# A change to a kernel

A Trainium2 kernel in Tile for eight cores. Each change is traced through the code before it is run; then its result is given, and at the end why.

## The inputs

From the reference program:

~~~python
D_MODEL = 1024
BATCH = 1
SEQ = 1024
DEPTH = 1
D_PLE = 256
D_FF = 2816
NH_M = 4
DV_M = D_MODEL // 8
DK_M = DV_M // 2
CHUNK_M = 64
CONV_W = 4
NH_F = 8
DH_F = D_MODEL // 16
Q_BLOCK = 128
D_MIX = NH_M * DV_M + NH_F * DH_F
IN_SIZES = (2 * NH_M * DK_M, NH_M * DV_M, NH_M * DV_M, 2 * NH_M,
            NH_F * DH_F, NH_F * DH_F, NH_F * DH_F, NH_F)
N_IN = sum(IN_SIZES)
EPS = 1e-6
MLSTM_F_BIAS = 3.0
FOX_F_BIAS = 2.0
kernel_name = "hymba_mlstm_fox_macaron"
_drawn_inputs = setup_float32
def setup_float32(seed: int = 0) -> dict:
    key = jax.random.key(0)
    ks = jax.random.split(key, 24)
    f32 = jnp.float32
    def nrm(k, shape, fan_in):
        return jax.random.normal(k, shape, f32) * fan_in ** -0.5
    def gain(k, n):
        return 1.0 + 0.02 * jax.random.normal(k, (DEPTH, n), f32)
    b_gates = jnp.concatenate(
        [0.1 * jax.random.normal(ks[9], (DEPTH, NH_M), f32),
         MLSTM_F_BIAS + 0.1 * jax.random.normal(ks[10], (DEPTH, NH_M), f32)], axis=-1)
    return {
        "x": jax.random.normal(ks[0], (BATCH, SEQ, D_MODEL), f32),
        "p": jax.random.normal(ks[1], (DEPTH, BATCH, SEQ, D_PLE), f32),
        "ffn1_norm": gain(ks[2], D_MODEL),
        "ffn1_w_gate": nrm(ks[3], (DEPTH, D_MODEL, D_FF), D_MODEL),
        "ffn1_w_up": nrm(ks[4], (DEPTH, D_MODEL, D_FF), D_MODEL),
        "ffn1_w_down": nrm(ks[5], (DEPTH, D_FF, D_MODEL), D_FF),
        "mix_norm": gain(ks[6], D_MODEL),
        "w_in": nrm(ks[7], (DEPTH, D_MODEL, N_IN), D_MODEL),
        "conv_qk": nrm(ks[8], (DEPTH, CONV_W, 2 * NH_M * DK_M), CONV_W),
        "b_mlstm_gates": b_gates,
        "b_fox_f": FOX_F_BIAS + 0.1 * jax.random.normal(ks[11], (DEPTH, NH_F), f32),
        "mlstm_out_norm": gain(ks[12], NH_M * DV_M),
        "fox_out_norm": gain(ks[13], NH_F * DH_F),
        "w_out": nrm(ks[14], (DEPTH, D_MIX, D_MODEL), D_MIX),
        "ffn2_norm": gain(ks[15], D_MODEL),
        "ffn2_w_gate": nrm(ks[16], (DEPTH, D_MODEL, D_FF), D_MODEL),
        "ffn2_w_up": nrm(ks[17], (DEPTH, D_MODEL, D_FF), D_MODEL),
        "ffn2_w_down": nrm(ks[18], (DEPTH, D_FF, D_MODEL), D_FF),
        "ple_gate_norm": gain(ks[19], D_MODEL),
        "w_ple_gate": nrm(ks[20], (DEPTH, D_MODEL, D_MODEL), D_MODEL),
        "w_ple_proj": nrm(ks[21], (DEPTH, D_PLE, D_MODEL), D_PLE),
        "ple_proj_norm": gain(ks[22], D_MODEL),
        "final_norm": 1.0 + 0.02 * jax.random.normal(ks[23], (D_MODEL,), f32),
    }
def setup_float32(seed=0):
    import zlib
    import numpy as np
    out = dict(_drawn_inputs(seed))
    spreads = {}
    factors = {'ffn1_norm': 5.541,
     'mix_norm': 2.888,
     'mlstm_out_norm': 58.832,
     'fox_out_norm': 35.842,
     'ffn2_norm': 8.0,
     'ple_gate_norm': 64.0,
     'ple_proj_norm': 60.92,
     'final_norm': 8.47}
    for name, (base, spread) in spreads.items():
        noise = np.random.default_rng([zlib.crc32(name.encode()), seed]).standard_normal(out[name].shape)
        drawn = base * np.exp(spread * noise) if base else spread * noise
        out[name] = __import__('jax').numpy.asarray(drawn.astype(out[name].dtype))
    for name, factor in factors.items():
        out[name] = (out[name] * factor).astype(out[name].dtype)
    return out
def setup_inputs():
    return {k: jnp.asarray(v).astype(jnp.bfloat16) for k, v in setup_float32(0).items()}
~~~

## The kernel

This version passes the check below. Parts that the changes do not touch are left out, as marked.

~~~python
from contextlib import ExitStack
import concourse.bass as bass
from concourse import mybir
from concourse.libnrt import PhysicalAddress, get_dma_mask_from_physical, logical_to_physical_core_id
ACT = mybir.ActivationFunctionType
ALU = mybir.AluOpType
BF = mybir.dt.bfloat16
HF = mybir.dt.float16
F32 = mybir.dt.float32
AX = mybir.AxisListType
CHIP = [list(range(8))]
D = 1024
KT = D // 128
FF = 1408
FT = FF // 128
CHUNKS = ((0, 2), (2, 3), (5, 4), (9, 2))
EPS = 1e-6
NEG = -1.0e30
def input_shard_spec():
    eight = ("core_a", "core_b", "hbm")
    spec = {"fox_out_norm": (None, eight)}
    for f in ("ffn1", "ffn2"):
        spec[f + "_w_gate"] = (None, None, "hbm")
        spec[f + "_w_up"] = (None, None, "hbm")
        spec[f + "_w_down"] = (None, "hbm", None)
    return spec
def kernel(tc, ins, outs):
    nc = tc.nc
    with ExitStack() as ctx:
        ctx.enter_context(nc.allow_non_contiguous_dma(reason="small strided loads"))
        ctx.enter_context(nc.allow_low_precision("16-bit operands of fp32 accumulations"))
        Kernel(tc, nc, ins, outs[0], ctx).run()
class Kernel:
    def __init__(self, tc, nc, ins, out, ctx):
        self.tc, self.nc, self.ins, self.out = tc, nc, ins, out
        pool = lambda name, bufs: ctx.enter_context(tc.sbuf_pool(name=name, bufs=bufs))
        self.cst = pool("cst", 1)
        self.wts = pool("wts", 1)
        self.act = pool("act", 1)
        self.wk = pool("wk", 2)
        self.ps = ctx.enter_context(tc.psum_pool(name="ps", bufs=1))
    def bank(self, name, shape=(128, 512), dt=F32, tag="misc"):
        return self.ps.tile(list(shape), dt, name=name, tag=tag, bufs=2)
    def rstd(self, ssq, n, name, scale=1.0):
        nc = self.nc
        shape = list(ssq.shape)
        r = self.wk.tile(shape, F32, name=name, tag="rstd" + str(shape[1]))
        q = 1.0 / (scale * scale)
        nc.vector.tensor_scalar(out=r[:], in0=ssq, scalar1=q / n, scalar2=q * EPS, op0=ALU.mult, op1=ALU.add)
        nc.gpsimd.tensor_tensor(out=r[:], in0=r[:], in1=self.mhalf[:].broadcast_to(shape), op=ALU.pow)
        return r
    def row_rstd(self, h, name, hold=None):
        nc = self.nc
        if name == "nm1_r":
            sq = self.act.tile([128, D], BF, name=name + "_sq", tag="x1")
        else:
            sq = self.wk.tile([128, D], BF, name=name + "_sq", tag="sq", bufs=1)
        own = "N" if name == "nm1_r" else ""
        ssq = self.wk.tile([128, 2], F32, name=name + "_ssq", tag="ssq" + own)
# ... lines 60 to 62 left out
        r = self.wk.tile([128, 1], F32, name=name, tag="rstd1" + own)
        i = nc.vector.scalar_tensor_tensor(out=r[:], in0=ssq[:, 0:1], scalar=D * EPS, in1=ssq[:, 1:2], op0=ALU.add, op1=ALU.add)
        if hold:
            self.after(i, hold)
        nc.gpsimd.tensor_tensor(out=r[:], in0=r[:], in1=self.mhalf[:], op=ALU.pow)
        return r
    def norm_T(self, h, gT, name, lat=2.0, hold=None, tag="misc"):
        nc = self.nc
        r = self.row_rstd(h, name + "_r", hold)
        dr = self.wk.tile([128, 128], HF, name=name + "_d", tag="diagN" if name == "nm1" else "diag")
        nc.vector.tensor_scalar(out=dr[:], in0=self.ident[:], scalar1=r[:], scalar2=D**0.5, op0=ALU.mult, op1=ALU.mult)
        yield 0.0, lat
        uT = self.act.tile([128, KT, 128], HF, name=name + "_T", tag="uTN" if name == "nm1" else "uT", bufs=1 if name == "nm1" else 2)
        g = gT[:].unsqueeze(2).broadcast_to([128, KT, 128])
        for n in range(2):
            pt = self.bank(name + "p", (128, 4, 128), tag=tag)
            for k in range(4):
                kk = n * 4 + k
                nc.tensor.matmul(pt[:, k, :], h[:, kk * 128 : (kk + 1) * 128], dr[:], start=True, stop=True)
            m = 4 - 2 * n
            self.mark[name] = nc.vector.tensor_tensor(out=uT[:, n * 4 : n * 4 + m, :], in0=pt[:, 0:m, :], in1=g[:, n * 4 : n * 4 + m, :], op=ALU.mult)
            for k in range(m, 4):
                nc.scalar.mul(uT[:, n * 4 + k, :], pt[:, k, :], gT[:, n * 4 + k : n * 4 + k + 1])
        yield 0.6, 0.8
        return uT
    def after(self, later, earlier):
        later, earlier = (getattr(i, "ins", i) for i in (later, earlier))
        info = mybir.DependencyInfo(mybir.DependencyClass.NoSync, mybir.DependencyReason.SCHED_ONLY)
        self.tc.add_manual_dep(later, earlier.name, info, reason="issue order")
    def pair_send(self, dst, src):
        tc = self.tc
        with tc.collective(replica_groups=CHIP, shared_outs=[dst], sems=1, alternate_barrier_sems=True) as cc:
            for arm in tc.SwitchCoreId([mybir.EngineType.Pool], n=128):
                me = int(arm)
                pa = PhysicalAddress.from_phys(me ^ 1)
                mask = get_dma_mask_from_physical(me, me ^ 1)
                cc.remote_dma(dst, src, remote_sem=cc.sems[0], pid=pa.pnc, routing_id=pa.rid, dma_engine_mask=mask)
            cc.wait_inc(cc.sems[0], 16, acquire=[dst], expected_ns=2500)
    def gather(self, cc, sem, every, o):
        for arm in self.tc.SwitchCoreId([mybir.EngineType.Pool], n=128):
            rank = arm.logical % 8
            core = lambda r: logical_to_physical_core_id(arm.logical - rank + r)
            masks = [get_dma_mask_from_physical(core(r), core(0)) for r in range(1, 8)]
            if rank:
                root = PhysicalAddress.from_phys(core(0))
                cc.remote_dma(every[:, rank, :], o[:], remote_sem=sem, pid=root.pnc, routing_id=root.rid, dma_engine_mask=masks[rank - 1])
            else:
                cc.wait_entry_barrier(synchronizes=[])
                cc.wait_inc(sem, sum(m.bit_count() for m in masks), acquire=[every[:]], expected_ns=1500)
    def spread(self, dst, src, **pattern):
        tc = self.tc
        with tc.collective(replica_groups=CHIP, shared_outs=[dst], sems=1) as cc:
            inc = cc.remote_dma_broadcast_einops(dst, src, remote_sem=cc.sems[0], **pattern)
            cc.wait_inc(cc.sems[0], inc, acquire=[dst])
    def constants(self):
        nc = self.nc
        c = self.cst
        self.ident = c.tile([128, 128], HF, name="ident")
        nc.gpsimd.memset(self.ident[:], 1.0)
        nc.gpsimd.affine_select(out=self.ident[:], in_=self.ident[:], pattern=[[-1, 128]], compare_op=ALU.is_equal, fill=0.0, base=0, channel_multiplier=1)
        self.identq = c.tile([128, 128], HF, name="identq")
        nc.vector.tensor_scalar_mul(self.identq[:], self.ident[:], 1.0 / 16)
        self.mhalf = c.tile([128, 1], F32, name="mhalf")
        nc.gpsimd.memset(self.mhalf[:], -0.5)
        self.identb = c.tile([128, 128], BF, name="identb")
        nc.vector.tensor_copy(self.identb[:], self.ident[:])
        self.maskq = c.tile([128, 128], BF, name="maskq")
        nc.gpsimd.memset(self.maskq[:], 0.0)
        nc.gpsimd.affine_select(out=self.maskq[:], in_=self.maskq[:], pattern=[[-1, 128]], compare_op=ALU.is_ge, fill=NEG, base=0, channel_multiplier=1)
        self.maskT = c.tile([128, 4, 128], BF, name="maskT")
        nc.gpsimd.memset(self.maskT[:], 0.0)
        nc.gpsimd.affine_select(out=self.maskT[:], in_=self.maskT[:], pattern=[[0, 4], [1, 128]], compare_op=ALU.is_ge, fill=NEG, base=0, channel_multiplier=-1)
        self.neg8 = c.tile([128, 128], HF, name="neg8")
        nc.gpsimd.memset(self.neg8[:], -8.0)
    def core_constants(self):
        nc, ins, c = self.nc, self.ins, self.cst
        pid_f = c.tile([68, 1], F32, name="pidf")
        pid_h = c.tile([68, 1], F32, name="pidh")
        iota = c.tile([68, 16], F32, name="iota")
        nc.gpsimd.iota(iota[:], [[1, 16]], base=0, channel_multiplier=0, allow_small_or_imprecise_dtypes=True)
        tab = nc.dram_tensor("pid_tab", [68, 16], F32, kind="Internal")
        nc.sync.dma_start(out=tab[:, :], in_=iota[:])
        nc.sync.dma_start(out=pid_f[:], in_=tab[:, bass.ds(self.pid, 1)])
        nc.sync.dma_start(out=pid_h[:], in_=tab[:, bass.ds(self.pid // 2, 1)])
        row = c.tile([68, 1], F32, name="rowi")
        nc.gpsimd.iota(row[:], [[1, 1]], base=0, channel_multiplier=1, allow_small_or_imprecise_dtypes=True)
        self.sel = c.tile([68, 2, 4], HF, name="sel")
        for n, cols in enumerate((((pid_h, 0, 1.0), (pid_h, 32, 1.0), (pid_h, 64, 1.0), (pid_f, 4, -1.0)), ((pid_h, 0, 1.0), (pid_h, 0, -1.0), (pid_h, 0, -1.0), (pid_f, 4, -1.0)))):
            for i, (pidt, base, value) in enumerate(cols):
                t = self.sel[:, n, i : i + 1]
                nc.vector.tensor_scalar(out=t, in0=row[:], scalar1=-float(base), scalar2=pidt[:], op0=ALU.add, op1=ALU.is_equal)
                if value != 1.0:
                    nc.vector.tensor_scalar_mul(t, t, value)
        self.selC = c.tile([68, 128], HF, name="selC")
        nc.vector.tensor_scalar_mul(self.selC[:], self.sel[:, 0, 3:4].broadcast_to([68, 128]), 8.0)
        self.selG = c.tile([68, 2, 128], HF, name="selG")
        for n in range(2):
            nc.vector.tensor_scalar_mul(self.selG[:, n, :], self.sel[:, n, 2:3].broadcast_to([68, 128]), -1.0)
        conv = c.tile([128, 2, 4], BF, name="conv")
        nc.gpsimd.memset(conv[0:64, :, :], 0.0)
        src = ins["conv_qk"][0].rearrange("w c -> c w")
        h64 = (self.pid // 2) * 64
        nc.sync.dma_start(out=conv[64:128, 0, :], in_=src[bass.ds(h64, 64), :])
        nc.sync.dma_start(out=conv[64:128, 1, :], in_=src[bass.ds(h64 + 256, 64), :])
        convf = c.tile([128, 2, 4], F32, name="convf")
        nc.vector.tensor_copy(convf[:], conv[:])
        self.taps = c.tile([128, 2, 4, 128], BF, name="taps")
        nc.gpsimd.memset(self.taps[:], 0.0)
        for a in range(2):
            for j in range(4):
                nc.vector.tensor_scalar_mul(self.taps[64:128, a, j, a * 64 : a * 64 + 64], self.ident[64:128, 64:128], convf[64:128, a, j : j + 1])
        b = c.tile([36, 1], BF, name="gb")
        nc.gpsimd.memset(b[:], 0.0)
        bm, bf = ins["b_mlstm_gates"], ins["b_fox_f"]
        nc.sync.dma_start(out=b[0:4, :], in_=bm[:, 4:8].rearrange("o c -> c o"))
        nc.sync.dma_start(out=b[4:12, :], in_=bf[:, :].rearrange("o c -> c o"))
        nc.sync.dma_start(out=b[32:36, :], in_=bm[:, 0:4].rearrange("o c -> c o"))
        self.gbias = c.tile([36, 1], F32, name="gbias")
        nc.vector.tensor_copy(self.gbias[:], b[:])
        self.gm = c.tile([128, 512], BF, name="gm")
        self.gf = c.tile([128, 64], BF, name="gf")
    def gain(self, src, tag):
        g = self.cst.tile([128, D], BF, name="g_" + tag, tag="g_" + tag)
        self.nc.sync.dma_start(out=g[:], in_=src.partition_broadcast(128))
        return g
    def gain_T(self, name):
        b = self.cst.tile([128, KT], BF, name="gTb_" + name)
        self.nc.sync.dma_start(out=b[:], in_=self.ins[name][0].rearrange("(k p) -> p k", p=128))
        g = self.cst.tile([128, KT], F32, name="gT_" + name)
        self.nc.gpsimd.tensor_copy(g[:], b[:])
        return g
    def load(self, tag, src, shape, after=None):
        t = self.wts.tile(list(shape), BF, name=tag, tag=tag)
        n = -(-shape[1] * shape[2] // 2048)
        step = shape[1] // n
        for o in range(0, shape[1], step):
            e = min(o + step, shape[1])
            self.paced(self.nc.sync.dma_start(out=t[:, o:e, :], in_=src[:, o:e, :]), after)
        return t
    def paced(self, inst, after=None):
        inst = getattr(inst, "ins", inst)
        dep = mybir.DependencyInfo(mybir.DependencyClass.Sync, mybir.DependencyReason.DATA)
        if self.pace and len(self.bulk) >= 2:
            self.tc.add_manual_dep(inst, self.bulk[-2].name, dep, reason="paced load")
        if after is not None:
            self.tc.add_manual_dep(inst, getattr(after, "ins", after).name, dep, reason="load after exchange")
        self.bulk.append(inst)
    def ffn_load(self, f, after=(None,) * 4, extra=None):
        ins = self.ins
        wg, wu, wd = ins[f + "_w_gate"][0], ins[f + "_w_up"][0], ins[f + "_w_down"][0]
        w = {}
        for c, (j0, nj) in enumerate(CHUNKS):
            o, n = j0 * 128, nj * 128
            for nm, src in (("g", wg), ("u", wu)):
                w[nm, c] = self.load(f"w{nm}{c}", src[:, o : o + n].rearrange("(k p) c -> p k c", p=128), (128, KT, n), after[c])
            w["d", c] = self.load(f"wd{c}", wd[o : o + n, :].rearrange("(j p) c -> p j c", p=128), (128, nj, D), after[c])
            if c == 0 and extra:
                extra()
        return w
    def win_load(self):
        nc = self.nc
        src = self.ins["w_in"][0]
        rows = lambda ap: ap.rearrange("(k p) c -> p k c", p=128)
        h = self.hbm
        self.wgate = self.wts.tile([128, KT, 36], BF, name="wgate")
        nc.gpsimd.memset(self.wgate[:], 0.0)
        for o, n, at in ((1540, 4, 0), (3080, 8, 4), (1536, 4, 32)):
            nc.sync.dma_start(out=self.wgate[:, :, at : at + n], in_=rows(src[:, o : o + n]))
# ... lines 231 to 238 left out
        nc.sync.dma_start(out=self.gf[:], in_=self.ins["fox_out_norm"][0].partition_broadcast(128))
    def halves(self, nm, tags, after=None):
        src = self.ins[nm][0]
        return [self.load(tags[n], src[:, n * 512 : (n + 1) * 512].rearrange("(k p) c -> p k c", p=128), (128, KT, 512), after) for n in range(2)]
    def ffn(self, f, w, uT, hold=()):
        nc = self.nc
        pd = [self.ps.tile([128, 512], F32, name=f"{f}pd{n}", tag=f"pd{n}", bufs=1) for n in range(2)]
        def chunk(j):
            c = next(i for i, (o, n) in enumerate(CHUNKS) if o <= j < o + n)
            return c, j - CHUNKS[c][0]
        def down(j, act):
            c, jj = chunk(j)
            for n in range(2):
                nc.tensor.matmul(pd[n][:], act[:], w["d", c][:, jj, n * 512 : (n + 1) * 512], start=(j == 0), stop=(j == FT - 1))
        prev = []
        for j in range(FT):
            c, jj = chunk(j)
            pg = self.bank(f"{f}pg", (128, 2, 128), tag="pg")
            for half, nm in enumerate("gu"):
                for k in range(KT):
                    nc.tensor.matmul(pg[:, half, :], w[nm, c][:, k, jj * 128 : (jj + 1) * 128], uT[:, k, :], start=(k == 0), stop=(k == KT - 1))
            if len(prev) == 2:
                down(*prev.pop(0))
            t = self.wk.tile([128, 128], F32, name=f"{f}t", tag="fft")
            nc.scalar.activation(t[:], pg[:, 0, :], ACT.Tanh, scale=0.5)
            s = self.wk.tile([128, 128], F32, name=f"{f}s", tag="ffs", bufs=1)
            i = nc.vector.scalar_tensor_tensor(out=s[:], in0=t[:], scalar=1.0, in1=pg[:, 0, :], op0=ALU.add, op1=ALU.mult)
            for first, mark in hold:
                if j >= first:
                    self.after(i, self.mark[mark])
            a = self.wk.tile([128, 128], HF, name=f"{f}a", tag="ffa", bufs=3)
            nc.vector.scalar_tensor_tensor(out=a[:], in0=s[:], scalar=1.0 / 32, in1=pg[:, 1, :], op0=ALU.mult, op1=ALU.mult)
            prev.append((j, a))
            yield 1.6, 0.0, 1
        for p in prev:
            down(*p)
        return pd
    def ffn_reduce(self, f, pd, h_in, h):
        nc = self.nc
        send = self.act.tile([128, D], HF, name=f + "send", tag="send")
        recv = self.act.tile([128, D], HF, name=f + "recv", tag="recv")
        nc.vector.tensor_scalar_mul(send[:, 0:512], pd[0][:], 8.0)
        nc.scalar.mul(send[:, 512:1024], pd[1][:], 8.0)
        self.pair_send(recv[:], send[:])
        for n in range(2):
            sl = slice(n * 512, (n + 1) * 512)
            nc.vector.scalar_tensor_tensor(out=h[:, sl], in0=pd[n][:], scalar=8.0, in1=h_in[:, sl], op0=ALU.mult, op1=ALU.add)
        yield 0.4, 3.5
        for n in range(2):
            sl = slice(n * 512, (n + 1) * 512)
            self.mark[f] = nc.vector.tensor_tensor(out=h[:, sl], in0=h[:, sl], in1=recv[:, sl], op=ALU.add)
    def project(self, ph, uT, tag):
# ... lines 291 to 294 left out
        ab = a.tile([12, 128], F32, name="ab", tag="abka")
        gl = a.tile([36, 128], F32, name="gl")
        nc.vector.tensor_scalar(out=gl[:], in0=pgt[:], scalar1=self.gbias[:], scalar2=None, op0=ALU.add)
        send = a.tile([128, 8, 192], HF, name="zsend", tag="zsend")
        recv = a.tile([128, 8, 192], HF, name="zrecv", tag=f"zrecv{ph}")
# ... lines 300 to 303 left out
        dst = send[0:64, :, 0:128].rearrange("p (t two) c -> p t two c", two=2)
# ... lines 305 to 313 left out
        dst = send[64:128, :, 0:128].rearrange("p (t hh two) c -> p t hh two c", t=2, two=2)
# ... lines 315 to 322 left out
        gp = a.tile([68, 2, 128], HF, name="gp")
        nc.vector.tensor_copy(gp[:, 0, :], gr[:])
        nc.vector.tensor_tensor(out=gp[:, 1, :], in0=gr[:], in1=gp[:, 0, :], op=ALU.subtract)
        gall = a.tile([68, 8, 2, 128], HF, name="gall", tag="gall")
# ... lines 327 to 330 left out
        src = pn[:].rearrange("p (s c) -> p s c", s=8)
        sent = nc.scalar.copy(send[:, :, 128:192], src)
        with self.tc.collective(replica_groups=CHIP, shared_outs=[gall[:], recv[:]], sems=1) as cc:
            inc = cc.remote_dma_broadcast_einops(gall[:].rearrange("p s a c -> p s (a c)"), gp[:].rearrange("p a c -> p (a c)"), remote_sem=cc.sems[0], repeat="R p c -> S p R c")
            inc += cc.remote_dma_broadcast_einops(recv[:], send[:], remote_sem=cc.sems[0], rearrange="R p S c -> S p R c")
            cc.wait_inc(cc.sems[0], inc, acquire=[gall[:], recv[:]])
        yield 1.8, 0.0
        po = self.bank("pzo", tag=tag)
        for k in range(KT):
            nc.tensor.matmul(po[:], uT[:, k, :], self.win["o"][:, k, :], start=(k == 0), stop=(k == KT - 1))
        t = self.wk.tile([128, 512], F32, name="to", tag="w512")
        i = nc.scalar.activation(t[:], po[:], ACT.Tanh, scale=0.5)
        self.after(i, sent)
        go = a.tile([128, 512], HF, name="go", tag=f"go{ph}")
# ... lines 345 to 350 left out
    def gates(self, ph, gall):
# ... lines 352 to 354 left out
        ends = a.tile([68, 4], F32, name="ends")
        nc.vector.tensor_tensor(out=ends[:], in0=g[:, :, 0, 127], in1=g[:, :, 1, 127], op=ALU.add)
        O = self.O
        nc.vector.tensor_tensor_scan(O[:, b0 + 1 : b0 + 5], ends[:], self.zer[0:68, :], O[:, b0 : b0 + 1], ALU.add, ALU.add)
        oh = a.tile([68, 2, 4], HF, name="oh")
        nc.vector.tensor_copy(oh[:, 0, :], O[:, b0 : b0 + 4])
        self.mark["oh", ph] = nc.vector.tensor_tensor(out=oh[:, 1, :], in0=O[:, b0 : b0 + 4], in1=oh[:, 0, :], op=ALU.subtract)
        def select(out, pairs):
            for i, (l, r) in enumerate(pairs):
                nc.tensor.matmul(out, l, r, start=(i == 0), stop=(i == len(pairs) - 1))
# ... lines 365 to 376 left out
        E = a.tile([128, 4, 128], F32, name="E", tag="E")
# ... lines 378 to 384 left out
        cb = a.tile([128, 512], F32, name="cb", tag=f"cb{ph}")
# ... lines 386 to 391 left out
    def conv(self, ph, recv):
# ... lines 393 to 407 left out
        th = self.wk.tile([128, 512], F32, name="th", tag="w512")
        pf = pcv[:].rearrange("p j c -> p (j c)")
        nc.scalar.activation(th[:], pf, ACT.Tanh, scale=0.5)
        qm = a.tile([64, 512], BF, name="qm")
        km = a.tile([64, 512], BF, name="km")
# ... lines 413 to 418 left out
    def mlstm(self, ph, recv, qm, km, E, sendY):
        nc, a = self.nc, self.act
        b0 = ph * 4
        F, W, G = (self.col[:, b0 : b0 + 4, i] for i in range(3))
        negR = self.negR
        ex = a.tile([128, 4, 4], F32, name="ex")
# ... lines 425 to 430 left out
        va = a.tile([128, 4, 65], HF, name="va")
# ... lines 432 to 437 left out
        ka = a.tile([128, 4, 64], BF, name="ka", tag="abka")
# ... lines 439 to 443 left out
        PT = a.tile([128, 512], BF, name="PT")
# ... lines 445 to 465 left out
        num = a.tile([128, 4, 65], F32, name="num")
# ... lines 467 to 471 left out
        den = a.tile([128, 4], F32, name="den")
# ... lines 473 to 475 left out
        h = a.tile([128, 4, 64], F32, name="hm", tag="hm")
        nc.vector.tensor_tensor(out=h[:], in0=num[:, :, 0:64], in1=den[:].unsqueeze(2).broadcast_to([128, 4, 64]), op=ALU.mult)
        sq = a.tile([128, 4, 64], HF, name="hsq", tag="hsq")
        nc.vector.scalar_tensor_tensor(out=sq[:], in0=h[:], scalar=1.0 / 128, in1=h[:], op0=ALU.mult, op1=ALU.mult)
        ssq = a.tile([128, 4, 1], F32, name="hssq")
        nc.vector.tensor_reduce(ssq[:, :, 0], sq[:], AX.X, ALU.add)
        two = lambda ap, c: ap.unsqueeze(2).broadcast_to([128, 4, 2, c])
# ... lines 483 to 487 left out
    def fox(self, ph, recv, sendY):
# ... lines 489 to 493 left out
        mp = a.tile([128, 4, 2], F32, name="mp")
        dg = a.tile([128, 4, 128], HF, name="dg")
        for i in range(4):
            for part in range(ph + 1):
                nb = i + 1 if part == ph else 4
                S = self.bank("S", tag="s1")
# ... lines 500 to 504 left out
                junk = self.wk.tile([128, 512], BF, name="junk", tag="junk", bufs=1)
# ... lines 506 to 516 left out
        P = a.tile([128, 3328], HF, name="P", tag="P")
        for j in range(n_all):
            i0 = max(0, j - b0)
            w = (4 - i0) * 128
            S = self.bank("ST", tag="s1")
# ... lines 522 to 535 left out
        rs = a.tile([128, 4], F32, name="rs")
        nc.vector.reciprocal(rs[:], po[:, :, 64])
        o = a.tile([128, 4, 64], F32, name="of", tag="hm")
        nc.vector.tensor_tensor(out=o[:], in0=po[:, :, 0:64], in1=rs[:].unsqueeze(2).broadcast_to([128, 4, 64]), op=ALU.mult)
        sq = a.tile([128, 4, 64], HF, name="osq", tag="hsq")
        nc.vector.scalar_tensor_tensor(out=sq[:], in0=o[:], scalar=1.0 / 64, in1=o[:], op0=ALU.mult, op1=ALU.mult)
        ssq = a.tile([128, 4], F32, name="ossq")
# ... lines 543 to 545 left out
        sy = sendY[0][:].rearrange("p (j two) c -> p j two c", two=2)
        two = lambda ap: ap.unsqueeze(2).broadcast_to([128, 4, 2, 64])
        nc.vector.tensor_tensor(out=sy[:, :, :, 0:64], in0=two(o[:]), in1=r[:].unsqueeze(2).unsqueeze(3).broadcast_to([128, 4, 2, 64]), op=ALU.mult)
        yield (1.4 if ph else 0.7), 0.0
    def mix_out(self, ph, sendY, go, h):
        nc, a = self.nc, self.act
        yf = a.tile([128, 8, 64], HF, name="recvF")
        rm = a.tile([128, 8, 68], HF, name="recvM")
        tc = self.tc
        with tc.collective(replica_groups=CHIP, shared_outs=[yf[:], rm[:]], sems=1) as cc:
            inc = sum(cc.remote_dma_broadcast_einops(d[:], s[:], remote_sem=cc.sems[0], rearrange="R p S c -> S p R c") for d, s in ((yf, sendY[0]), (rm, sendY[1])))
            cc.wait_inc(cc.sems[0], inc, acquire=[yf[:], rm[:]])
        yield 0.0, 3.5
        ssq = a.tile([128, 4], F32, name="yssq")
        nc.vector.tensor_reduce(ssq[:], rm[:, :, 64:66].rearrange("p (h two) o -> p h two o", two=2), AX.XY, ALU.add)
        ym = a.tile([128, 4, 128], HF, name="ym")
        self.mark["ym", ph] = nc.vector.tensor_tensor(out=ym[:].rearrange("p h (two c) -> p (h two) c", two=2), in0=rm[:, :, 0:64], in1=go[:].rearrange("p (s c) -> p s c", s=8), op=ALU.mult)
        r = self.rstd(ssq[:], 1, "yr")
        self.mark["ymr", ph] = nc.vector.tensor_tensor(out=ym[:], in0=ym[:], in1=r[:].unsqueeze(2).broadcast_to([128, 4, 128]), op=ALU.mult)
        yield 0.0, 1.5
        yT = a.tile([128, KT, 128], HF, name="yT")
        for n in (1, 0):
            pt = self.bank("yTp", (128, 4, 128), HF)
            for k in range(4):
                nc.tensor.transpose(pt[:, k, :], yf[:, 2 * k : 2 * k + 2, :] if n else ym[:, k, :], self.ident[:])
            if n:
                nc.scalar.copy(yT[:, 4:8, :], pt[:])
            else:
                self.mark["yT", ph] = nc.vector.tensor_copy(yT[:, 0:4, :], pt[:])
        yield 0.6, 0.6
        for n in range(2):
            pw = self.bank("pw")
            for k in (4, 5, 6, 7, 0, 1, 2, 3):
                self.mark["pw", ph] = nc.tensor.matmul(pw[:], yT[:, k, :], self.wout[n][:, k, :], start=(k == 4), stop=(k == 3))
            sl = slice(n * 512, (n + 1) * 512)
            nc.vector.tensor_tensor(out=h[:, sl], in0=pw[:], in1=h[:, sl], op=ALU.add)
        yield 3.5, 0.5
    def ple(self, ph, g, wp, pr):
        nc, a = self.nc, self.act
        pt = self.bank("ppT", (128, 2, 128), BF)
        for k in range(2):
            nc.tensor.transpose(pt[:, k, :], pr[:, k * 128 : (k + 1) * 128], self.identb[:])
        pT = self.wk.tile([128, 2, 128], BF, name="pT_sb", tag="pT", bufs=1)
        nc.vector.tensor_copy(pT[:], pt[:])
        pleh = a.tile([128, D], HF, name="pleh", tag=f"x{ph}")
        sq = self.wk.tile([128, D], BF, name="plesq", tag="sq", bufs=1)
        ssq = a.tile([128, 2], F32, name="plessq")
        for n in range(2):
            sl = slice(n * 512, (n + 1) * 512)
            pp = self.bank("pple")
            for k in range(2):
                nc.tensor.matmul(pp[:], pT[:, k, :], wp[:, k, sl], start=(k == 0), stop=(k == 1))
            nc.scalar.activation(sq[:, sl], pp[:], ACT.Square, accum_out=ssq[:, n : n + 1])
            nc.vector.tensor_tensor(out=pleh[:, sl], in0=pp[:], in1=g[:, sl], op=ALU.mult)
        s1 = a.tile([128, 1], F32, name="ples1")
        nc.vector.tensor_tensor(out=s1[:], in0=ssq[:, 0:1], in1=ssq[:, 1:2], op=ALU.add)
        r = self.rstd(s1[:], D, "pler", 0.5)
        nc.vector.tensor_scalar_mul(pleh[:], pleh[:], r[:])
        yield 1.0, 0.0
        return pleh
    def gate_norm(self, ph, h, gg):
        nc, a = self.nc, self.act
        r = self.row_rstd(h, f"n3{ph}_r")
        nc.vector.tensor_scalar_mul(r[:], r[:], 256.0)
        uT = a.tile([128, KT, 128], HF, name=f"n3{ph}_T", tag="uT", bufs=2)
        g = gg[:].unsqueeze(2).broadcast_to([128, KT, 128])
        for n in range(2):
            pt = self.bank(f"n3{ph}p", (128, 4, 128))
            for k in range(4):
                kk = n * 4 + k
                nc.tensor.matmul(pt[:, k, :], h[:, kk * 128 : (kk + 1) * 128], self.identq[:], start=True, stop=True)
            m = 4 - 2 * n
            nc.vector.tensor_tensor(out=uT[:, n * 4 : n * 4 + m, :], in0=pt[:, 0:m, :], in1=g[:, n * 4 : n * 4 + m, :], op=ALU.mult)
            for k in range(m, 4):
                nc.scalar.mul(uT[:, n * 4 + k, :], pt[:, k, :], gg[:, n * 4 + k : n * 4 + k + 1])
        yield 0.6, 0.8
        return uT, r
    def finish(self, ph, h, uT, r, pleh, gfin, tag, cc, every):
        nc = self.nc
        ssq = self.wk.tile([128, 3], F32, name=f"n4{ph}_ssq", tag="ssq3")
        sq = self.wk.tile([128, D], BF, name=f"n4{ph}_sq", tag="sq", bufs=1)
        for i, (o, w) in enumerate(((0, 512), (512, 256), (768, 256))):
            n, c = o // 512, o % 512
            pw = self.bank("pgate", tag=tag)
            for k in range(KT):
                nc.tensor.matmul(pw[:, 0:w], uT[:, k, :], self.wple[n][:, k, c : c + w], start=(k == 0), stop=(k == KT - 1))
            sl = slice(o, o + w)
            t = self.wk.tile([128, 512], F32, name="tg", tag="w512")
            nc.scalar.activation(t[:, 0:w], pw[:, 0:w], ACT.Tanh, scale=r[:])
            d = nc.vector.scalar_tensor_tensor(out=t[:, 0:w], in0=t[:, 0:w], scalar=1.0, in1=pleh[:, sl], op0=ALU.add, op1=ALU.mult)
            if ph == 0:
                self.after(d, self.mark["ffn21"])
            nc.vector.tensor_tensor(out=h[:, sl], in0=t[:, 0:w], in1=h[:, sl], op=ALU.add)
            nc.scalar.activation(sq[:, sl], h[:, sl], ACT.Square, accum_out=ssq[:, i : i + 1])
            if i == 1:
                nc.vector.scalar_tensor_tensor(out=ssq[:, 0:1], in0=ssq[:, 0:1], scalar=D * EPS, in1=ssq[:, 1:2], op0=ALU.add, op1=ALU.add)
            yield w / 256, 0.0
        rf = self.wk.tile([128, 1], F32, name=f"n4{ph}_r", tag="rstd1")
        nc.vector.tensor_tensor(out=rf[:], in0=ssq[:, 0:1], in1=ssq[:, 2:3], op=ALU.add)
        nc.gpsimd.tensor_tensor(out=rf[:], in0=rf[:], in1=self.mhalf[:], op=ALU.pow)
        o = self.wk.tile([128, 512], BF, name="o", tag=f"o{ph}", bufs=1)
        cols = bass.ds(self.vhbm * 512, 512)
        nc.vector.scalar_tensor_tensor(out=o[:], in0=h[:, cols], scalar=rf[:], in1=gfin[:, cols], op0=ALU.mult, op1=ALU.mult)
        self.gather(cc, cc.sems[ph], every, o)
        dst = self.out[0, ph * 512 : ph * 512 + 512, :].rearrange("(r p) (two c) -> p r two c", p=128, two=2)
        src = every[:].rearrange("p (r two) c -> p r two c", two=2)
        with self.tc.If(self.pid == 0):
            nc.sync.dma_start(out=dst[:, :, 1, :], in_=src[:, :, 1, :])
            nc.sync.dma_start(out=dst[:, 1:4, 0, :], in_=src[:, 1:4, 0, :])
            nc.sync.dma_start(out=dst[:, 0, 0, :], in_=o[:])
        yield 0.0, 0.0
    def run(self):
        nc, ins, a, c = self.nc, self.ins, self.act, self.cst
        self.bulk, self.pace = [], False
        self.mark = {}
        self.pid = nc.sync.partition_id()
        self.hbm = self.pid % 2
        pair = self.pid // 2
        self.vhbm = nc.vector.partition_id() % 2
        x = []
        for ph in range(2):
            x.append(a.tile([128, D], BF, name=f"x{ph}", tag=f"x{ph}"))
        rows = lambda t, ph: t[bass.ds(pair * 128 + ph * 512, 128), :]
        nc.sync.dma_start(out=x[0][:], in_=rows(ins["x"][0], 0))
        self.constants()
        gain_g1 = self.gain_T("ffn1_norm")
        w1 = self.ffn_load("ffn1", extra=lambda: nc.sync.dma_start(out=x[1][:], in_=rows(ins["x"][0], 1)))
        g1, gmix = gain_g1, self.gain_T("mix_norm")
        self.pace = True
        self.win_load()
        g2, gg = (self.gain_T(n) for n in ("ffn2_norm", "ple_gate_norm"))
        self.rows = a.tile([68, 128], F32, name="rows")
        nc.gpsimd.memset(self.rows[:], 0.0)
        self.zer = c.tile([128, 4], F32, name="zer")
        nc.gpsimd.memset(self.zer[:], 0.0)
        self.col = a.tile([128, 8, 4], F32, name="col")
        self.negR = a.tile([128, 9], F32, name="negR")
        nc.gpsimd.memset(self.negR[:, 0:1], 0.0)
        self.O = a.tile([68, 9], F32, name="O")
        nc.gpsimd.memset(self.O[:], 0.0)
        self.C = a.tile([64, 7, 65], F32, name="C")
        self.Cb = a.tile([64, 7, 65], BF, name="Cb")
        self.vf = a.tile([128, 8, 65], HF, name="vf")
        nc.gpsimd.memset(self.vf[:, :, 64:65], 1.0)
        self.cb, self.zrecv = [], []
        h = [a.tile([128, D], HF, name=f"h{ph}", tag=f"h{ph}") for ph in range(2)]
        state = {}
        def ffn1(ph):
            hold = ((4, "ffn10"),) if ph else ()
            pd = yield from self.ffn("ffn1", w1, state["n1", ph], hold)
            yield from self.ffn_reduce(f"ffn1{ph}", pd, x[ph], h[ph])
        def n1(ph):
            state["n1", ph] = yield from self.norm_T(x[ph], g1, f"n1{ph}", hold=self.mark["n10"] if ph else None)
        def z(ph):
            tag = "pg" if ph else "misc"
            uT = yield from self.norm_T(h[ph], gmix, f"nm{ph}", hold=self.mark["dg", 0] if ph else None, tag=tag)
            state["z", ph] = yield from self.project(ph, uT, tag)
            self.zrecv.append(state["z", ph][0])
        def mixer(ph):
            recv, go, gall = state["z", ph]
            sy = a.tile([128, 8, 64], HF, name="sendF", tag=f"sendF{ph}"), a.tile([128, 8, 68], HF, name="sendM", tag=f"sendM{ph}")
            nc.vector.memset(sy[1][:, :, 66:68], 0.0)
            state["y", ph] = sy, go
            qm, km = yield from self.conv(ph, recv)
            E = yield from self.gates(ph, gall)
            state["mix", ph] = qm, km, E
        def heads(ph):
            recv, sy = state["z", ph][0], state["y", ph][0]
            yield self.mlstm(ph, recv, *state["mix", ph], sy)
            yield from self.fox(ph, recv, sy)
        def mix_out(ph):
            yield from self.mix_out(ph, *state["y", ph], h[ph])
        def n2(ph):
            state["n2", ph] = yield from self.norm_T(h[ph], g2, f"n2{ph}", hold=None if ph else self.mark["oh", 1])
        def ple():
            state["pleh"] = []
            for ph in range(2):
                pr = a.tile([128, 256], BF, name="prow", tag=f"prow{ph}")
                nc.sync.dma_start(out=pr[:], in_=rows(ins["p"][0, 0], ph))
                p = yield from self.ple(ph, state["gp"], state["wp"], pr)
                state["pleh"].append(p)
            state["gfin"] = self.gain(ins["final_norm"][:], "a")
            nc.vector.tensor_scalar_mul(state["gfin"][:], state["gfin"][:], D**0.5)
        def ffn2(ph):
            pd = yield from self.ffn("ffn2", state["w2"], state["n2", ph], () if ph else ((0, ("oh", 1)), (6, ("ym", 1))))
            yield from self.ffn_reduce(f"ffn2{ph}", pd, h[ph], h[ph])
        def n3(ph):
            state["n3", ph] = yield from self.gate_norm(ph, h[ph], gg)
        def finish(ph, cc, every):
            yield from self.finish(ph, h[ph], *state["n3", ph], state["pleh"][ph], state["gfin"], "misc" if ph else "s1", cc, every)
        interleave(n1(0))
        interleave(n1(1))
        interleave(ffn1(0))
        interleave(z(0))
        interleave(ffn1(1))
        self.wout = self.halves("w_out", ("wout0", "wout1"))
        state["w2"] = self.ffn_load("ffn2")
        state["gp"] = self.gain(ins["ple_proj_norm"][0], "a")
        interleave(mixer(0))
        interleave(heads(0))
        interleave(mix_out(0))
        interleave(z(1))
        state["wp"] = self.load("win_m", ins["w_ple_proj"][0].rearrange("(k p) c -> p k c", p=128), (128, 2, D))
        self.wple = self.halves("w_ple_gate", ("win_f", "win_v"))
        interleave(mixer(1))
        interleave(n2(0))
        interleave(heads(1))
        interleave(ple())
        interleave(mix_out(1))
        interleave(n2(1))
        interleave(ffn2(0))
        interleave(n3(0))
        interleave(ffn2(1))
        interleave(n3(1))
        every = [self.wts.tile([128, 8, 512], BF, name=f"every{ph}", tag="win_o" if ph else "wout0") for ph in range(2)]
        with self.tc.collective(replica_groups=CHIP, shared_outs=[e[:] for e in every], sems=2, alternate_barrier_sems=True) as cc:
            for ph in range(2):
                interleave(finish(ph, cc, every[ph]))
def interleave(*chains):
    now = 0.0
    live = [[0.0, 0, float(i), c] for i, c in enumerate(chains)]
    while live:
        ready = [e for e in live if e[0] <= now]
        if not ready:
            now = min(e[0] for e in live)
            continue
        e = min(ready, key=lambda e: (e[1], e[2]))
        try:
            step = next(e[3])
        except StopIteration:
            live.remove(e)
            continue
        if not isinstance(step, tuple):
            live.append([now, 0, e[2] - 0.1, step])
            continue
        cost, lat, *rank = step
        now += cost
        e[0], e[1] = now + lat, rank[0] if rank else 0
~~~

## The check

Each version is built for the chip and then run in the instruction-level simulator with its race detector on. The run must end, and the outputs must be finite and agree with the reference within bounds. A version can fail by a data race, a semaphore race, a deadlock, NaN or inf, wrong values, a read of memory that it has not written, or a refusal by the build. The simulator fills memory that was never written with NaN and refuses most reads of bytes that still belong to an earlier tile. Tile gives a tile its slot at its first write; tiles of one tag take their slots in the order in which the code first writes them, while other ready work may be reordered; a deadlock over slots is found when the kernel is built.

## Change 1, to the kernel above

~~~diff
--- before.py
+++ after.py
@@ -105,7 +105,7 @@
             masks = [get_dma_mask_from_physical(core(r), core(0)) for r in range(1, 8)]
             if rank:
                 root = PhysicalAddress.from_phys(core(0))
-                cc.remote_dma(every[:, rank, :], o[:], remote_sem=sem, pid=root.pnc, routing_id=root.rid, dma_engine_mask=masks[rank - 1])
+                cc.remote_dma(every[:, rank - 1, :], o[:], remote_sem=sem, pid=root.pnc, routing_id=root.rid, dma_engine_mask=masks[rank - 1])
             else:
                 cc.wait_entry_barrier(synchronizes=[])
                 cc.wait_inc(sem, sum(m.bit_count() for m in masks), acquire=[every[:]], expected_ns=1500)
@@ -182,8 +182,8 @@
         self.gm = c.tile([128, 512], BF, name="gm")
         self.gf = c.tile([128, 64], BF, name="gf")
     def gain(self, src, tag):
-        g = self.cst.tile([128, D], BF, name="g_" + tag, tag="g_" + tag)
-        self.nc.sync.dma_start(out=g[:], in_=src.partition_broadcast(128))
+        g = self.cst.tile([128, 512], BF, name="g_" + tag, tag="g_" + tag)
+        self.nc.sync.dma_start(out=g[:], in_=src[bass.ds(self.hbm * 512, 512)].partition_broadcast(128))
         return g
     def gain_T(self, name):
         b = self.cst.tile([128, KT], BF, name="gTb_" + name)
@@ -587,16 +587,16 @@
             nc.tensor.transpose(pt[:, k, :], pr[:, k * 128 : (k + 1) * 128], self.identb[:])
         pT = self.wk.tile([128, 2, 128], BF, name="pT_sb", tag="pT", bufs=1)
         nc.vector.tensor_copy(pT[:], pt[:])
-        pleh = a.tile([128, D], HF, name="pleh", tag=f"x{ph}")
+        pleh = a.tile([128, 512], HF, name="pleh", tag=f"x{ph}")
         sq = self.wk.tile([128, D], BF, name="plesq", tag="sq", bufs=1)
         ssq = a.tile([128, 2], F32, name="plessq")
         for n in range(2):
-            sl = slice(n * 512, (n + 1) * 512)
             pp = self.bank("pple")
             for k in range(2):
-                nc.tensor.matmul(pp[:], pT[:, k, :], wp[:, k, sl], start=(k == 0), stop=(k == 1))
-            nc.scalar.activation(sq[:, sl], pp[:], ACT.Square, accum_out=ssq[:, n : n + 1])
-            nc.vector.tensor_tensor(out=pleh[:, sl], in0=pp[:], in1=g[:, sl], op=ALU.mult)
+                nc.tensor.matmul(pp[:], pT[:, k, :], wp[:, n, k, :], start=(k == 0), stop=(k == 1))
+            nc.scalar.activation(sq[:, n * 512 : (n + 1) * 512], pp[:], ACT.Square, accum_out=ssq[:, n : n + 1])
+            if n == 0:
+                nc.vector.tensor_tensor(out=pleh[:], in0=pp[:], in1=g[:], op=ALU.mult)
         s1 = a.tile([128, 1], F32, name="ples1")
         nc.vector.tensor_tensor(out=s1[:], in0=ssq[:, 0:1], in1=ssq[:, 1:2], op=ALU.add)
         r = self.rstd(s1[:], D, "pler", 0.5)
@@ -620,40 +620,47 @@
                 nc.scalar.mul(uT[:, n * 4 + k, :], pt[:, k, :], gg[:, n * 4 + k : n * 4 + k + 1])
         yield 0.6, 0.8
         return uT, r
-    def finish(self, ph, h, uT, r, pleh, gfin, tag, cc, every):
-        nc = self.nc
-        ssq = self.wk.tile([128, 3], F32, name=f"n4{ph}_ssq", tag="ssq3")
+    def finish(self, ph, h, uT, r, pleh, gfin, tag):
+        nc = self.nc
+        hf = self.act.tile([128, 512], HF, name=f"hf{ph}", tag=f"hf{ph}")
+        o = self.act.tile([128, 516], HF, name="o", tag=f"o{ph}")
+        ssq = o[:, 512:516].bitcast(F32)
         sq = self.wk.tile([128, D], BF, name=f"n4{ph}_sq", tag="sq", bufs=1)
-        for i, (o, w) in enumerate(((0, 512), (512, 256), (768, 256))):
-            n, c = o // 512, o % 512
-            pw = self.bank("pgate", tag=tag)
+        for i in range(2):
+            pw = self.bank("pgate", (128, 256), tag=tag)
+            sl = slice(i * 256, i * 256 + 256)
             for k in range(KT):
-                nc.tensor.matmul(pw[:, 0:w], uT[:, k, :], self.wple[n][:, k, c : c + w], start=(k == 0), stop=(k == KT - 1))
-            sl = slice(o, o + w)
+                nc.tensor.matmul(pw[:], uT[:, k, :], self.wple[:, k, sl], start=(k == 0), stop=(k == KT - 1))
             t = self.wk.tile([128, 512], F32, name="tg", tag="w512")
-            nc.scalar.activation(t[:, 0:w], pw[:, 0:w], ACT.Tanh, scale=r[:])
-            d = nc.vector.scalar_tensor_tensor(out=t[:, 0:w], in0=t[:, 0:w], scalar=1.0, in1=pleh[:, sl], op0=ALU.add, op1=ALU.mult)
+            nc.scalar.activation(t[:, 0:256], pw[:], ACT.Tanh, scale=r[:])
+            d = nc.vector.scalar_tensor_tensor(out=t[:, 0:256], in0=t[:, 0:256], scalar=1.0, in1=pleh[:, sl], op0=ALU.add, op1=ALU.mult)
             if ph == 0:
                 self.after(d, self.mark["ffn21"])
-            nc.vector.tensor_tensor(out=h[:, sl], in0=t[:, 0:w], in1=h[:, sl], op=ALU.add)
-            nc.scalar.activation(sq[:, sl], h[:, sl], ACT.Square, accum_out=ssq[:, i : i + 1])
-            if i == 1:
-                nc.vector.scalar_tensor_tensor(out=ssq[:, 0:1], in0=ssq[:, 0:1], scalar=D * EPS, in1=ssq[:, 1:2], op0=ALU.add, op1=ALU.add)
-            yield w / 256, 0.0
-        rf = self.wk.tile([128, 1], F32, name=f"n4{ph}_r", tag="rstd1")
-        nc.vector.tensor_tensor(out=rf[:], in0=ssq[:, 0:1], in1=ssq[:, 2:3], op=ALU.add)
-        nc.gpsimd.tensor_tensor(out=rf[:], in0=rf[:], in1=self.mhalf[:], op=ALU.pow)
-        o = self.wk.tile([128, 512], BF, name="o", tag=f"o{ph}", bufs=1)
-        cols = bass.ds(self.vhbm * 512, 512)
-        nc.vector.scalar_tensor_tensor(out=o[:], in0=h[:, cols], scalar=rf[:], in1=gfin[:, cols], op0=ALU.mult, op1=ALU.mult)
-        self.gather(cc, cc.sems[ph], every, o)
-        dst = self.out[0, ph * 512 : ph * 512 + 512, :].rearrange("(r p) (two c) -> p r two c", p=128, two=2)
-        src = every[:].rearrange("p (r two) c -> p r two c", two=2)
+            nc.vector.tensor_tensor(out=hf[:, sl], in0=t[:, 0:256], in1=h[:, bass.ds(self.vhbm * 512 + i * 256, 256)], op=ALU.add)
+            nc.scalar.activation(sq[:, sl], hf[:, sl], ACT.Square, scale=D**-0.5, accum_out=ssq[:, i : i + 1])
+            nc.vector.tensor_tensor(out=o[:, sl], in0=hf[:, sl], in1=gfin[:, sl], op=ALU.mult)
+        return o
+    def store(self, ph, o, every):
+        nc = self.nc
+        ssq = self.wk.tile([128, 8, 2], F32, name="fssq", tag="fssq", bufs=1)
+        nc.vector.tensor_copy(ssq[:, 0, :], o[:, 512:516].bitcast(F32))
+        nc.vector.tensor_copy(ssq[:, 1:8, :], every[:, :, 512:516].bitcast(F32))
+        r = self.wk.tile([128, 4], F32, name=f"n4{ph}_s", tag="fs")
+        nc.vector.tensor_reduce(r[:], ssq[:].rearrange("p (j two) c -> p j two c", two=2), AX.XY, ALU.add)
+        r = self.rstd(r[:], 1, f"n4{ph}_r")
+        fin = self.wts.tile([128, 4, D], BF, name=f"fin{ph}", tag="wout1" if ph else "win_v")
+        dst = self.out[0, ph * 512 : ph * 512 + 512, :].rearrange("(r p) c -> p r c", p=128)
+        for j in (0, 3, 1, 2):
+            for half in range(2):
+                src = every[:, 2 * j + half - 1, 0:512] if j + half else o[:, 0:512]
+                to = fin[:, j, half * 512 : half * 512 + 512]
+                if j == 3:
+                    nc.scalar.mul(to, src, r[:, j : j + 1])
+                else:
+                    nc.vector.tensor_scalar_mul(to, src, r[:, j : j + 1])
         with self.tc.If(self.pid == 0):
-            nc.sync.dma_start(out=dst[:, :, 1, :], in_=src[:, :, 1, :])
-            nc.sync.dma_start(out=dst[:, 1:4, 0, :], in_=src[:, 1:4, 0, :])
-            nc.sync.dma_start(out=dst[:, 0, 0, :], in_=o[:])
-        yield 0.0, 0.0
+            for j in (0, 1, 3, 2):
+                nc.sync.dma_start(out=dst[:, j, :], in_=fin[:, j, :])
     def run(self):
         nc, ins, a, c = self.nc, self.ins, self.act, self.cst
         self.bulk, self.pace = [], False
@@ -725,14 +732,11 @@
                 p = yield from self.ple(ph, state["gp"], state["wp"], pr)
                 state["pleh"].append(p)
             state["gfin"] = self.gain(ins["final_norm"][:], "a")
-            nc.vector.tensor_scalar_mul(state["gfin"][:], state["gfin"][:], D**0.5)
         def ffn2(ph):
             pd = yield from self.ffn("ffn2", state["w2"], state["n2", ph], () if ph else ((0, ("oh", 1)), (6, ("ym", 1))))
             yield from self.ffn_reduce(f"ffn2{ph}", pd, h[ph], h[ph])
         def n3(ph):
             state["n3", ph] = yield from self.gate_norm(ph, h[ph], gg)
-        def finish(ph, cc, every):
-            yield from self.finish(ph, h[ph], *state["n3", ph], state["pleh"][ph], state["gfin"], "misc" if ph else "s1", cc, every)
         interleave(n1(0))
         interleave(n1(1))
         interleave(ffn1(0))
@@ -745,8 +749,11 @@
         interleave(heads(0))
         interleave(mix_out(0))
         interleave(z(1))
-        state["wp"] = self.load("win_m", ins["w_ple_proj"][0].rearrange("(k p) c -> p k c", p=128), (128, 2, D))
-        self.wple = self.halves("w_ple_gate", ("win_f", "win_v"))
+        state["wp"] = self.wts.tile([128, 2, 2, 512], BF, name="wp", tag="win_m")
+        for n in range(2):
+            cols = bass.ds(((self.pid + n) % 2) * 512, 512)
+            self.paced(nc.sync.dma_start(out=state["wp"][:, n, :, :], in_=ins["w_ple_proj"][0][:, cols].rearrange("(k p) c -> p k c", p=128)))
+        self.wple = self.load("win_f", ins["w_ple_gate"][0][:, bass.ds(self.hbm * 512, 512)].rearrange("(k p) c -> p k c", p=128), (128, KT, 512))
         interleave(mixer(1))
         interleave(n2(0))
         interleave(heads(1))
@@ -757,10 +764,16 @@
         interleave(n3(0))
         interleave(ffn2(1))
         interleave(n3(1))
-        every = [self.wts.tile([128, 8, 512], BF, name=f"every{ph}", tag="win_o" if ph else "wout0") for ph in range(2)]
+        every = [self.wts.tile([128, 7, 516], HF, name=f"every{ph}", tag="wout0" if ph else "win_o") for ph in range(2)]
+        for e in every:
+            nc.gpsimd.memset(e[:], 0.0)
         with self.tc.collective(replica_groups=CHIP, shared_outs=[e[:] for e in every], sems=2, alternate_barrier_sems=True) as cc:
+            o = []
             for ph in range(2):
-                interleave(finish(ph, cc, every[ph]))
+                o.append(self.finish(ph, h[ph], *state["n3", ph], state["pleh"][ph], state["gfin"], "misc" if ph else "s1"))
+                self.gather(cc, cc.sems[ph], every[ph], o[ph])
+            for ph in range(2):
+                self.store(ph, o[ph], every[ph])
 def interleave(*chains):
     now = 0.0
     live = [[0.0, 0, float(i), c] for i, c in enumerate(chains)]
~~~

### Trace

1. The diff, hunk by hunk.
 - `gather`: the destination slot changes from `rank` to `rank - 1`; same semaphore and masks.
 - `gain`: tile of 512 columns, loaded from offset `self.hbm * 512`; tag `g_a`.
 - `ple`: `pleh` is 512 wide (tag `x{ph}`), `wp` is indexed `[:, n, k, :]`, and only n = 0 writes `pleh`.
 - `finish`: works on one half; new act tiles `hf{ph}` and `o{ph}` (516 halves, the last four seen as two F32).
 - `store`: new; tiles `fssq`, `fs`, `fin{ph}` (tags `win_v`, `wout1`); eight scalings, four output DMAs.
 - `run`: the `D**0.5` scaling of `gfin` and the local `finish` wrapper go.
 - `wp` is filled by two DMAs into `win_m`; `wple` is one tile in `win_f`.
 - `every` becomes `[128, 7, 516]` HF in `win_o`, `wout0`, memset first; both gathers come before both stores.

2. Gather indices. Ranks 1, 4 and 7 write slots 0, 3 and 6 of seven, each 516 halves wide, from `o[:]` of `[128, 516]` HF. Both ends have one dtype, so no cast arises. In `store`, j = 0, half = 0 takes `o`; j = 0, half = 1 takes slot 0 (rank 1); j = 1, half = 0 takes slot 1 (rank 2); j = 3, half = 1 takes slot 6 (rank 7). Rank 2·pair + hbm holds row block pair and column half hbm, which matches `pair * 128 + ph * 512` and `vhbm * 512`. The `ssq` table puts rank 0 at 0 and slots 0..6 at 1..7, so pairs (2j, 2j+1) are the two halves of row block j. The mapping is consistent.

3. Half columns. `gain` loads columns hbm·512 of `ple_proj_norm` and `final_norm`. `cols = bass.ds(((self.pid + n) % 2) * 512, 512)` gives n = 0 the core's own half and n = 1 the other: on pid 5, n = 0 loads 512..1023 and n = 1 loads 0..511. `pleh` is made at n = 0 with the own-half `g`, while Square runs for both n, so the row sum still covers 1024 columns. `wp` is 2·2·512·2 = 4096 bytes, the old `(128, 2, D)` size, and both n blocks are written before a matmul reads them. `wple` splits into two DMAs of four k each, k = 0..7 complete, in 8192 bytes. The row of `h` that is added is `vhbm * 512 + i * 256`: on an odd core 512..767, then 768..1023. All four half-selectors agree.

4. Is the final norm still right without `D**0.5`? Square now has `scale=D**-0.5`, so each accumulator holds a quarter-row sum divided by 1024. `tensor_reduce` over XY of `[128, 4, 2, 2]` adds two ranks and two quarters, giving the mean square. `rstd(r[:], 1, ...)` has q = 1 and computes (mean + 1e-6)^-0.5. The former code computed (sum + D·EPS)^-0.5 times sqrt(D), the same number. `r` is applied once per row block in `store`.

5. Could the unnormalised product overflow HF? `o` holds h times `gfin`, with `gfin` near 8.47. Reaching 65504 needs h near 7700. `h` was already HF; `pleh` times (1 + tanh) is bounded by about 61 times a unit-RMS row's largest values, a few hundred, and the FFN and mixer terms have scales in the tens. There is a wide margin. HF rounding is finer than the BF output, so precision holds.

6. The bitcast. `o[:, 512:516].bitcast(F32)` starts at byte 1024, two F32 columns. The slots of `every` are 1032 bytes apart, and 1032/4 = 258, so `every[:, :, 512:516]` starts on whole words in every slot. The Trainium skill (SBUF page) requires element alignment, and this meets it. Both `accum_out` columns, i = 0 and 1, are written, so all 516 halves of `o` exist before the remote DMA reads them. The scalings stop at column 512 and do not touch the sums.

7. Engine legality. The new additions read SBUF on VectorE with both inputs starting at partition 0, so the different-quadrant hang does not apply. `pw` of 256 F32 is 1 KiB, inside one bank; KT matmuls with start at k = 0 and stop at 7 form one group, and the first quarter's tile is distinct from the second's. ScalarE reads PSUM for Tanh, then SBUF. No GpSimd instruction gains a PSUM operand: the memsets target SBUF.

8. Who writes `every` before the first read? `store` now reads it on all eight cores, where formerly `If(self.pid == 0)` guarded the reads. On cores 1..7 nothing remote arrives, but `nc.gpsimd.memset(e[:], 0.0)` covers all 7·516. Their sums for foreign blocks are 0, giving 1e-6^-0.5 = 1000, finite, times 0. On core 0 the seven remote slots replace the zeros. No unwritten byte is read.

9. Can a peer's write land before core 0's memset? The memsets come before `tc.collective`, which names both tiles in `shared_outs`; entry readiness covers earlier accesses of those tiles, the memset being one like the older readers of the slot. Later reads are ordered by `acquire=[every[:]]` in the root arm on Pool, and the VectorE and ScalarE reads depend on that through the tile. The semaphores stay separate: `cc.sems[0]` and `cc.sems[1]`, one gather each, each awaited at the full mask sum. No increment of phase 1 can meet phase 0's wait.

10. Slots and cycles. `every0` takes `win_o`, last read in `project(1)`; `every1` takes `wout0` and `fin1` takes `wout1`, last read in `mix_out(1)`. `wple` leaves `win_v`, so `fin0` waits for the projection's user of that tag (its load is left out). Each `every` is 7224 bytes and `fin` 8192, against slots that held 8192. `wp` in `win_m` is unchanged in size. All earlier holders end before the collective in code order, and neither phase's `finish` needs the other's `store`. `self.after(d, self.mark["ffn21"])` has its mark, set by `ffn_reduce` earlier. Core 0's Pool waits in gather 0, then 1; peers send both without needing core 0's stores. No cycle forms.

11. Space. New `hf` 2·1024 and `o` 2·1032 bytes, against 2·1024 of old `o` and 1024 saved in `g_a`; small tiles are a few tens of bytes. Growth is about 1 KiB; the total cannot be formed.

12. Output. `fin` is BF and `[128, 4, 1024]`; j = 0, 3, 1, 2 fill all four blocks by two halves, and the DMAs store j = 0, 1, 3, 2 under the pid test. The removed `If` DMAs read `every` and `o` directly; their place is taken by tracked reads of `fin`. All 1024 rows are covered over two phases.

13. Weighing. No step ends in a failure. The riskiest new access is the unconditional read of `every` on all cores, together with remote writes following a local memset; `nc.gpsimd.memset(e[:], 0.0)` before the collective, its `shared_outs`, and `acquire=[every[:]]` close it. Residual doubt lies in the space total and in the builder's handling of the bitcast views. The forecast is a pass.

Verdict before the run: it passes the check (chance of passing: 82 in 100).

### Result

The version produced NaN or inf.

~~~text
concourse.bass_interp.WorkerFailure: Worker process crashed during simulation: 3 (exit code 1), 7 (exit code 1), 8 (exit code 1)
Worker 3 raised bass_rust.NonfiniteError: o_3009 has 6 nan elements, 0.009084302325581396%
(The other workers' errors are in this exception's `raised`, and on stderr.)
~~~

## Trying a fix

Worker 3's message says `o_3009` has 6 nan elements, 0.009084302325581396%. Six over that share is 66048 = 128 · 516: the whole of `o` counted as HF, which is how `gather` hands it to `remote_dma`. Step 6 checks only the alignment of `ssq = o[:, 512:516].bitcast(F32)`. Each F32 sum also yields a low half-word of mantissa bits, which read as HF has five exponent ones about once in 32. There are 256 such words, so about eight are expected and six fit. The sums themselves are finite. The change set this off by allocating `o` as `[128, 516], HF`. The repair can move the same bytes in a type in which both parts are finite. F32 does: a finite HF in the high half-word never fills the F32 exponent. `every` receives the same bytes, so both tiles become F32 and only the products are viewed as HF.

~~~diff
--- before.py
+++ after.py
@@ -624,6 +624,7 @@
         nc = self.nc
         hf = self.act.tile([128, 512], HF, name=f"hf{ph}", tag=f"hf{ph}")
-        o = self.act.tile([128, 516], HF, name="o", tag=f"o{ph}")
-        ssq = o[:, 512:516].bitcast(F32)
+        o = self.act.tile([128, 258], F32, name="o", tag=f"o{ph}")
+        y = o[:, 0:256].bitcast(HF)
+        ssq = o[:, 256:258]
         sq = self.wk.tile([128, D], BF, name=f"n4{ph}_sq", tag="sq", bufs=1)
         for i in range(2):
@@ -639,11 +640,11 @@
             nc.vector.tensor_tensor(out=hf[:, sl], in0=t[:, 0:256], in1=h[:, bass.ds(self.vhbm * 512 + i * 256, 256)], op=ALU.add)
             nc.scalar.activation(sq[:, sl], hf[:, sl], ACT.Square, scale=D**-0.5, accum_out=ssq[:, i : i + 1])
-            nc.vector.tensor_tensor(out=o[:, sl], in0=hf[:, sl], in1=gfin[:, sl], op=ALU.mult)
+            nc.vector.tensor_tensor(out=y[:, sl], in0=hf[:, sl], in1=gfin[:, sl], op=ALU.mult)
         return o
     def store(self, ph, o, every):
         nc = self.nc
         ssq = self.wk.tile([128, 8, 2], F32, name="fssq", tag="fssq", bufs=1)
-        nc.vector.tensor_copy(ssq[:, 0, :], o[:, 512:516].bitcast(F32))
-        nc.vector.tensor_copy(ssq[:, 1:8, :], every[:, :, 512:516].bitcast(F32))
+        nc.vector.tensor_copy(ssq[:, 0, :], o[:, 256:258])
+        nc.vector.tensor_copy(ssq[:, 1:8, :], every[:, :, 256:258])
         r = self.wk.tile([128, 4], F32, name=f"n4{ph}_s", tag="fs")
         nc.vector.tensor_reduce(r[:], ssq[:].rearrange("p (j two) c -> p j two c", two=2), AX.XY, ALU.add)
@@ -653,5 +654,5 @@
         for j in (0, 3, 1, 2):
             for half in range(2):
-                src = every[:, 2 * j + half - 1, 0:512] if j + half else o[:, 0:512]
+                src = (every[:, 2 * j + half - 1, 0:256] if j + half else o[:, 0:256]).bitcast(HF)
                 to = fin[:, j, half * 512 : half * 512 + 512]
                 if j == 3:
@@ -765,5 +766,5 @@
         interleave(ffn2(1))
         interleave(n3(1))
-        every = [self.wts.tile([128, 7, 516], HF, name=f"every{ph}", tag="wout0" if ph else "win_o") for ph in range(2)]
+        every = [self.wts.tile([128, 7, 258], F32, name=f"every{ph}", tag="wout0" if ph else "win_o") for ph in range(2)]
         for e in every:
             nc.gpsimd.memset(e[:], 0.0)
~~~

Every transfer of `o[:]` is now read as 258 F32 columns: two finite sums and 256 words each holding two finite HF products, so no NaN pattern can occur. Byte counts, slots, row pitch and semaphore totals are unchanged: 258 · 4 = 516 · 2. The new risk is the narrowing bitcast from F32 to HF, used for one write view and the reads in `store`, and a fault in `store` that the crash hid. Both look small against the exact match of the count. Chance of passing: 86 in 100.

The patched version passed the check.

The passing run bears out that the HF view of the sums was the fault and that the narrowing `bitcast(HF)` views work; the patched version was not run on a chip. The patch only quiets the check: the same 1032 bytes per partition are sent, and nothing of the change is given up. Retyping `every` was not tested alone. The try's "checks only the alignment" is too narrow: step 6 also checks that all 516 halves are written and that the scalings spare the sums.

## Why change 1 failed

The deciding rule is that the simulator judges elements as numbers of the dtype in which they are accessed, though the transfer is a copy with one dtype at both ends and the sums are only computed on as F32. The messages state no such rule; the count and the passing run bear it out. The failing instruction is not named; it is likely the `cc.remote_dma` of `o[:]`.

Before the change `o` held BF rows only, and the sums stayed in their own F32 tile `ssq`, so no F32 bits were accessed as 16-bit numbers.

On a chip nothing would go wrong; only the checker objects.

The trace in hindsight. Step 6 is the place: it checked that `every[:, :, 512:516]` "starts on whole words in every slot", that all 516 halves are written and that the scalings spare the sums. It did not ask what the halves of a sum are as fp16 numbers when the whole tile `o[:]` is sent. Step 5 tested the HF range for the rows only, columns 0 to 511.

Step 10 also errs on the waits: `cc.wait_inc` by default executes nothing and holds no engine, so Pool does not wait for the arrivals in gather 0 and then 1. What waits is the later accesses to `every`, through `acquire=[every[:]]`; the join pads the other arms. The step's conclusion that no cycle forms stands, as the patched version keeps those lines and was built and run. Step 13 did mention "the builder's handling of the bitcast views" as residual doubt, but it looked to the build, not to the values.

To carry over. Where a change packs F32 values into a 16-bit tile through `bitcast` and then moves the whole tile, check whether the raw halves can be NaN in the dtype of the view through which the move reads them. Declaring the tile F32 and viewing finite fp16 data in it avoids that.
